# A change to a kernel

A Trainium2 kernel in Tile. Each change is traced through the code before it is run; then its result is given, and at the end why.

## The inputs

From the reference program:

~~~python
D_MODEL = 1024
BATCH = 1
SEQ = 256
DEPTH = 2
GRID_W = 64
CTX_LEN = 256
EPS = 1e-6
F32 = jnp.float32
MLA_HEADS = 8
MLA_NOPE = 64
MLA_ROPE = 32
MLA_V = 64
MLA_Q_LORA = 256
MLA_KV_LORA = 128
ROPE_NF = MLA_ROPE // 4
ROPE_BASE = 10000.0
Q_BLOCK = 128
HY_CH = 512
HY_ORDER = 2
HY_BANDS = 16
HY_EMB_DIM = 1 + 2 * HY_BANDS
HY_FILTER_WIDTH = 64
HY_SIN_FREQ = 1.0
HY_DECAY_TARGET = 1e-2
HY_FAST_DECAY = 0.3
HY_SLOW_DECAY = 1.5
HY_MIN_DECAY = math.log(HY_DECAY_TARGET) / HY_SLOW_DECAY
HY_MAX_DECAY = math.log(HY_DECAY_TARGET) / HY_FAST_DECAY
AB_IN = MLA_Q_LORA + MLA_KV_LORA + MLA_ROPE + (HY_ORDER + 1) * HY_CH
AB_OUT = MLA_HEADS * MLA_V + HY_CH
HG_EXPAND = 128
HG_HEADS = D_MODEL // HG_EXPAND
HG_WIDTH = HG_HEADS * HG_EXPAND
HG_CHUNK = 64
FFN_HIDDEN = 2816
N_EVEN = (DEPTH + 1) // 2
N_ODD = DEPTH // 2
kernel_name = 'hybrid_mla_hyena_hgrn2_prefix_dit'
~~~

The reference program's inputs, by name, type and shape:

~~~text
x: float32 [1, 256, 1024]
c: float32 [1, 1024]
ctx: float32 [1, 256, 1024]
c_ctx: float32 [1024]
mod_w: float32 [2, 1024, 6144]
mod_b: float32 [2, 6144]
norm1_g: float32 [2, 1024]
norm2_g: float32 [2, 1024]
ffn_w_up: float32 [2, 1024, 5632]
ffn_conv_w: float32 [2, 3, 5632]
ffn_conv_b: float32 [2, 5632]
ffn_w_down: float32 [2, 2816, 1024]
ab_w_in: float32 [1, 1024, 1952]
mla_q_norm_g: float32 [1, 256]
mla_w_q_b: float32 [1, 256, 768]
mla_kv_norm_g: float32 [1, 128]
mla_w_kv_b: float32 [1, 128, 1024]
hy_conv_w: float32 [1, 3, 1536]
hy_conv_b: float32 [1, 1536]
hy_w1: float32 [1, 33, 64]
hy_b1: float32 [1, 64]
hy_w2: float32 [1, 64, 64]
hy_b2: float32 [1, 64]
hy_w3: float32 [1, 64, 2048]
hy_bias: float32 [1, 2, 512]
ab_w_out: float32 [1, 1024, 1024]
hg_w_in: float32 [1, 1024, 5120]
hg_lb_logits: float32 [2, 2, 1024]
hg_norm_g: float32 [1, 128]
hg_w_out: float32 [1, 1024, 1024]
final_norm_g: float32 [1024]
~~~

## The kernel

This version passes the check below. Parts that the changes do not touch are left out, as marked.

~~~python
import math
from contextlib import ExitStack, contextmanager
import numpy as np
import concourse.bass as bass
import concourse.tile as tile
from concourse import mybir
F32 = mybir.dt.float32
F32R = mybir.dt.float32r
U8 = mybir.dt.uint8
AF = mybir.ActivationFunctionType
ALU = mybir.AluOpType
AX = mybir.AxisListType
PSUM = bass.MemoryType.PSUM
D = 1024
SEQ = 256
HID = 2816
NHB = HID // 128
EPS = 1e-6
def constants():
# ... lines 20 to 22 left out
    tp = np.arange(128)
# ... lines 24 to 41 left out
    rows = SEQ // 64
# ... lines 43 to 81 left out
GSB = 2
ENG = dict(pn=(0, 1, 0, 0), pt=(0, 0, 1, 0), q=1, kv=(1, 1), es=1, uh=0, po=1, pr=2, c1=0, zl=0, zh=2, hwh=1, hwl=2, am=(0, 0), sd=(0, 0), ov=1)
class Kern:
    def __init__(self, ctx, tc, A, out):
        self.tc, self.nc, self.A, self.out = tc, tc.nc, A, out
# ... lines 87 to 92 left out
        self.modb = "sc"
        self.tags, self.nmm = ["mm"], 0
    def pool(self, name, side="left"):
        return self.tc.tile_pool(name=name, bufs=1, side=side, reuse_waits="tile")
# ... lines 97 to 108 left out
    def cp(self, e, dst, src):
        return self.nc.scalar.copy(dst, src) if e == 1 else self.tt(e).tensor_copy(dst, src)
    def mul_s(self, e, dst, src, k):
        if e == 1:
            return self.nc.scalar.mul(dst, src, k)
        return self.tt(e).tensor_scalar(dst, src, k, None, op0=ALU.mult)
    def bank(self, tag):
        return self.ps.tile([128, 512], F32, tag=tag, bufs=self.nbank[tag], name=tag)
    def mmps(self):
        self.nmm += 1
        return self.bank(self.tags[self.nmm % len(self.tags)])
    def tpps(self):
        return self.bank("tp")
    def load_raw(self, W, kb0, nkb, c0, n):
        pool, bufs = self.wp, self.RB
        if self.rawp:
            self.nraw += 1
            if self.nraw % (self.RB + self.rawp[1]) >= self.RB:
                pool, bufs = self.rawp
        raw = pool.tile([128, 2048], F32, tag="raw", bufs=bufs, name="raw")
        v = raw[:, : nkb * n].rearrange("p (k n) -> p k n", k=nkb)
        dma = self.nc.sync.dma_start(
            out=v, in_=W[kb0 * 128 : (kb0 + nkb) * 128, c0 : c0 + n].rearrange("(k p) n -> p k n", p=128)
        )
        self.raw_dma = dma.ins
        return v
    def split_w(self, v, pool=None):
        nc = self.nc
        k, n = v.shape[1], v.shape[2]
        pool = pool or self.wp
        bufs = self.HB if pool is self.wp else self.hb
        hi = pool.tile([128, 1024], F32R, tag="hi", bufs=bufs, name="hi")
        lo = pool.tile([128, 1024], F32R, tag="lo", bufs=bufs, name="lo")
        hv = hi[:, : k * n].rearrange("p (k n) -> p k n", k=k)
        lv = lo[:, : k * n].rearrange("p (k n) -> p k n", k=k)
        nc.scalar.copy(hv, v)
        nc.vector.tensor_tensor(lv, v, hv.bitcast(F32), op=ALU.subtract)
        return hv, lv
    def mm3(self, ps, l, r, start, stop):
        mm = self.nc.tensor.matmul
        mm(ps, lhsT=l[0], rhs=r[0], start=start, stop=False)
        mm(ps, lhsT=l[0], rhs=r[1], start=False, stop=False)
        return mm(ps, lhsT=l[1], rhs=r[0], start=False, stop=stop)
# ... lines 152 to 157 left out
    def gemm_b(self, actf, kbs, tiles, W, wkb0, c0, n, evac, last=1, behind=()):
# ... lines 159 to 163 left out
        for g in groups:
            parts = []
            with self.after(behind if g is not groups[0] else ()):
                for c, m in g:
                    raw = self.load_raw(W, wkb0 + c, m, c0, n)
# ... lines 169 to 179 left out
    def setup(self):
        nc, A, const = self.nc, self.A, self.const
        ncol = sum(k for _, k in COLS)
        self.ones = const.tile([128, 128], F32R, name="ones")
        self.ident = const.tile([128, 128], F32, name="ident")
# ... lines 185 to 187 left out
        self.ah = const.tile([128, 8, 512], F32R, name="ah")
        self.al = const.tile([128, 8, 512], F32R, name="al")
# ... lines 190 to 196 left out
    def cv(self, name, i, n=1):
        o = OFF[name] + i
        return self.colt[:, o : o + n]
    def mod_chunk(self, layer, part, half):
        self.mod_finish(self.mod_row(layer, part, half), layer, part, half)
    def mod_row(self, layer, part, half):
        nc = self.nc
        c0 = part * D + half * 512
        ps = self.bank(self.modb)
        W = self.A["mod_w"][layer]
        ops = []
        for h in range(4):
            raw = self.modp.tile([128, 2, 512], F32, tag="mraw", bufs=self.MB, name="mraw")
            self.mod_dma = nc.sync.dma_start(out=raw, in_=W[h * 256 : h * 256 + 256, c0 : c0 + 512].rearrange("(k p) n -> p k n", p=128)).ins
            ops += [(self.cs[:, 2 * h + k, :], raw[:, k, :]) for k in range(2)]
        for n, (l, r) in enumerate(ops):
            j = n % 4
            pe = nc.tensor.matmul(ps[32 * j : 32 * j + 32, :], lhsT=l, rhs=r, start=(n < 4), stop=(n >= len(ops) - 4),
                                  tile_position=(0, 32 * j))
        self.mod_pe = pe.ins
        row = self.modp.tile([128, 512], F32, tag="modrow", bufs=1, name="modrow")
        nc.scalar.copy(row, ps)
        return row
    def mod_finish(self, row, layer, part, half):
        nc = self.nc
        pc = self.bank(self.modb)
        for b in range(4):
            pe = nc.tensor.transpose(pc[:, self.tok(b)], row[:, self.tok(b)], self.ident)
        self.mod_pe = pe.ins
        dst = self.modc[:, layer, part, half * 4 : half * 4 + 4, :]
        bias = self.cv("mod_b", layer * 48 + part * 8 + half * 4, 4).unsqueeze(2).broadcast_to((128, 4, 2))
        nc.vector.tensor_reduce(dst, pc.rearrange("p (b j r) -> p b r j", b=4, j=4)[:, :, 0:2, :], axis=AX.X, op=ALU.add)
        nc.vector.tensor_tensor(dst, dst, bias, op=ALU.add)
        if part in (1, 4):
            gname = "norm1_g" if part == 1 else "norm2_g"
            gc = self.cv(gname, layer * 8 + half * 4, 4).unsqueeze(2).broadcast_to((128, 4, 2))
            sc = self.scal[:, layer, part // 3, half * 4 : half * 4 + 4, :]
            nc.vector.scalar_tensor_tensor(sc, dst, 1.0, gc, op0=ALU.add, op1=ALU.mult)
    def mod_vec(self, layer, part, half, seqs):
        nc = self.nc
        c0 = part * D + half * 512
        W = self.A["mod_w"][layer]
        acc = [self.modp.tile([128, 512], F32, tag="macc", bufs=2, name="macc") for s in seqs]
        for h in range(4):
            raw = self.modp.tile([128, 2, 512], F32, tag="mraw", bufs=self.MB, name="mraw")
            nc.sync.dma_start(out=raw, in_=W[h * 256 : h * 256 + 256, c0 : c0 + 512].rearrange("(k p) n -> p k n", p=128))
            for k in range(2):
                for s in seqs:
                    c, w = self.cs[:, 2 * h + k, s : s + 1], raw[:, k, :]
                    if h == 0 and k == 0:
                        nc.vector.tensor_scalar(acc[s], w, c, None, op0=ALU.mult)
                    else:
                        nc.vector.scalar_tensor_tensor(acc[s], w, c, acc[s], op0=ALU.mult, op1=ALU.add)
        for s in seqs:
            pc = self.bank(self.modb)
            for b in range(4):
                nc.tensor.transpose(pc[:, self.tok(b)], acc[s][:, self.tok(b)], self.ident)
            dst = self.modc[:, layer, part, half * 4 : half * 4 + 4, s]
            nc.vector.tensor_reduce(dst, pc.rearrange("p (b r) -> p b r", b=4), axis=AX.X, op=ALU.add)
            nc.vector.tensor_tensor(dst, dst, self.cv("mod_b", layer * 48 + part * 8 + half * 4, 4), op=ALU.add)
            if part in (1, 4):
                gc = self.cv("norm1_g" if part == 1 else "norm2_g", layer * 8 + half * 4, 4)
                nc.vector.scalar_tensor_tensor(self.scal[:, layer, part // 3, half * 4 : half * 4 + 4, s], dst, 1.0, gc,
                                               op0=ALU.add, op1=ALU.mult)
    def gate_rows(self, pool, G, layer, part, seqs, parts=None, tag=("gdg", 1), e=2):
# ... lines 262 to 264 left out
        one = self.ident.unsqueeze(1).broadcast_to((128, 4, 128))
# ... lines 266 to 311 left out
    def modulate(self, pool, xns, s, layer, which, kps=range(4)):
        nc = self.nc
        for kp in kps:
            tp = self.tpps()
# ... lines 316 to 321 left out
            for b in range(2):
                k = 2 * kp + b
                act = nc.scalar.activation(h[:, b, :], tp[:, b * 256 : b * 256 + 256], AF.Identity,
                                     scale=self.scal[:, layer, which, k, s : s + 1],
                                     bias=self.modc[:, layer, 3 * which, k, s : s + 1])
# ... lines 327 to 331 left out
    def tile_mod(self, pool, xn, t, layer, which, q):
        nc = self.nc
        tp = self.tpps()
# ... lines 335 to 337 left out
        for k in range(4):
            self.mod_act = nc.scalar.activation(h[:, k, :], tp[:, self.tok(k)], AF.Identity,
                                                scale=self.scal[:, layer, which, q + k, 0:1],
                                                bias=self.modc[:, layer, 3 * which, q + k, 0:1]).ins
# ... lines 342 to 348 left out
    def after(self, anchors):
        with ExitStack() as st:
            for a in anchors:
                st.enter_context(self.tc.issue_after(a))
            yield
# ... lines 354 to 372 left out
    def conv3(self, y, ps, nseq, w, b):
        nc = self.nc
        nc.scalar.activation(y, ps, AF.Identity, scale=w[1], bias=b)
        yv = y.rearrange("p (s t) -> p s t", s=nseq)
        pv = ps.rearrange("p (s t) -> p s t", s=nseq)
        nc.vector.scalar_tensor_tensor(yv[:, :, 1:], pv[:, :, : SEQ - 1], w[0], yv[:, :, 1:], op0=ALU.mult, op1=ALU.add)
        nc.vector.scalar_tensor_tensor(yv[:, :, : SEQ - 1], pv[:, :, 1:], w[2], yv[:, :, : SEQ - 1], op0=ALU.mult, op1=ALU.add)
    def ffn_load(self, layer, b0):
        W = self.A["ffn_w_up"][layer]
# ... lines 382 to 389 left out
    def ffn(self, pool, gpool, layer, nseq, G, fillers, sss, first=None, behind=(), ahead={}):
        nc, A = self.nc, self.A
# ... lines 392 to 399 left out
        for p0, p1 in parts:
            for b0 in range(p0, p1, 2):
# ... lines 402 to 404 left out
                for sp in range(spl):
                    for b in (b0, b0 + 1):
                        o = (b - b0) * 128
                        for kind, r in ((0, rg), (1, rv)):
                            if sp == 0:
                                if (b, kind) in ps:
                                    continue
                                if (b, kind) not in wt:
                                    with self.after(behind if b0 == 0 else ()):
                                        wt[b, kind] = self.split_w(r[:, :, o : o + 128])
                                ps[b, kind] = self.mmps()
                            h, l = wt[b, kind]
                            c = slice(sp * w, sp * w + w)
                            for k in range(8):
                                self.mm3(ps[b, kind][:, c], (h[:, k, :], l[:, k, :]),
                                         (self.ah[:, k, c], self.al[:, k, c]), k == 0, k == 7)
                        if sp == spl - 1:
                            ys = []
                            for kind in range(2):
                                y = pool.tile([128, ntok], F32, tag=f"y{kind}", bufs=2, name="y")
                                blk = kind * 22 + b
                                self.conv3(y, ps[b, kind][:, :ntok], nseq, [cw(0, blk), cw(1, blk), cw(2, blk)],
                                           self.cv("ffn_conv_b", layer * 44 + blk))
                                ys.append(y)
                            nc.scalar.activation(ys[0], ys[0], AF.Silu)
                            nc.gpsimd.tensor_tensor(ys[1], ys[0], ys[1], op=ALU.mult)
                            nc.scalar.copy(gh[:, b - p0, :], ys[1])
                            nc.vector.tensor_tensor(gl[:, b - p0, :], ys[1], gh[:, b - p0, :].bitcast(F32), op=ALU.subtract)
                if fillers:
                    fillers.pop(0)()
            gt = lambda kb, t: (gh[:, kb, t * 128 : t * 128 + 128], gl[:, kb, t * 128 : t * 128 + 128])
            mkres = self.resid(gpool, G, sss if p1 == NHB else None)
            for c in range(2):
                self.gemm_b(gt, list(range(p1 - p0)), tiles, Wd, p0, c * 512, 512, mkres(c),
                            last=2 if (c == 1 and p1 == NHB) else 1)
                if fillers:
                    fillers.pop(0)()
    def sin_reduced(self, pool, out, ps, bias):
        nc = self.nc
        n = ps.shape[1]
        C1, C2, C3 = 6.28125, 0.0019350051879882812, 3.019916e-07
# ... lines 446 to 448 left out
        nc.vector.tensor_scalar(a, ps, bias, None, op0=ALU.add)
        nc.vector.tensor_scalar(k, a, 1.0 / (2.0 * math.pi), MAGIC, op0=ALU.mult, op1=ALU.add)
        nc.vector.tensor_scalar(k, k, -MAGIC, None, op0=ALU.add)
        for c in (C1, C2, C3):
# ... lines 453 to 455 left out
    def spec_features(self, tmp):
        nc, A = self.nc, self.A
# ... lines 458 to 469 left out
        ps = self.tpps()
        nc.tensor.matmul(ps[:64, :256], lhsT=w1, rhs=z, start=True, stop=True)
        self.sin_reduced(tmp, a1, ps[:64, :256], b1)
        ps = self.tpps()
        nc.tensor.matmul(ps[:64, :256], lhsT=w2, rhs=a1, start=True, stop=True)
        self.sin_reduced(tmp, a2[:64, :], ps[:64, :256], b2)
        ps = self.tpps()
        for _ in range(5):
            nc.tensor.matmul(ps[:, :256], lhsT=self.cs[:, 0:4, :], rhs=self.cs[:, :, :], start=True, stop=True)
        nc.sync.dma_start(out=self.ident, in_=A["ident"])
        self.spec_in = (a2, w3)
    def spec_tables(self, sp, tmp):
        nc, A = self.nc, self.A
# ... lines 483 to 487 left out
    def spec_order(self, o, kp, tmp):
        nc, A = self.nc, self.A
# ... lines 490 to 493 left out
        for par in range(2):
            hf = tmp.tile([128, 512], F32, tag="hf", bufs=1, name="hf")
            hb = tmp.tile([128, 512], F32, tag="hb", bufs=1, name="hb")
            for d, h in ((0, hf), (1, hb)):
                pp = self.mmps()
# ... lines 499 to 503 left out
            p = tmp.tile([128, 512], F32, tag="hp", bufs=2, name="hp")
            m = tmp.tile([128, 512], F32, tag="hmn", bufs=2, name="hmn")
            nc.vector.tensor_tensor(p, hf, hb, op=ALU.add)
            nc.gpsimd.tensor_tensor(m, hf, hb, op=ALU.subtract)
            pm.append((p, m))
        for ri in range(2):
            E, O = self.mmps(), self.mmps()
            nc.tensor.matmul(E, lhsT=self.dft[:, ri, :], rhs=pm[0][ri], start=True, stop=True)
            nc.tensor.matmul(O, lhsT=self.dft[:, 2 + ri, :], rhs=pm[1][ri], start=True, stop=True)
            es = tmp.tile([128, 512], F32, tag="es", bufs=1, name="es")
            nc.scalar.copy(es, E)
            nc.vector.tensor_tensor(self.K[o][:, ri, :], es, O, op=ALU.add)
            nc.vector.tensor_tensor(self.K[o][:, 2 + ri, :], es, O, op=ALU.subtract)
    def long_conv(self, pool, src, s, o, hf, evac, dve=0):
        nc = self.nc
        tp = self.bank("cv")
        for par in range(2):
            for c in range(2):
                sv = src[:, 2 * hf + c, s * 256 : s * 256 + 256].rearrange("p (t two) -> p two t", two=2)[:, par, :]
                nc.tensor.transpose(tp[:, par * 256 + c * 128 : par * 256 + c * 128 + 128], sv, self.ident)
        uh = pool.tile([128, 512], F32R, tag="uh", bufs=1, name="uh")
# ... lines 525 to 530 stand in the diff
                self.mm3(P[:, ri * 256 : ri * 256 + 256], [d[:, b, :] for d in self.dftr], (uh[:, x], ul[:, x]), True, True)
        es = pool.tile([128, 512], F32, tag="uw", bufs=2, name="es")
        self.cp(ENG["es"], es, E)
        am = [pool.tile([128, 512], F32, tag=f"ua{x}", bufs=1, name="ua") for x in range(2)]
        nc.vector.tensor_tensor(am[0], es, O, op=ALU.add)
        nc.vector.tensor_tensor(am[1], es, O, op=ALU.subtract)
        K = self.K[o]
        sd = []
        for x in range(2):
            eng = nc.vector if x < dve else nc.gpsimd
            a = am[x]
            av = a.rearrange("p (r c) -> p r c", r=2)
            t = pool.tile([128, 512], F32, tag="uw", bufs=2, name="ut1")
            k0 = K[:, 2 * x : 2 * x + 2, hf * 256 : hf * 256 + 256]
            k1 = self.fap(K[:, 2 * x + 1, hf * 256 : hf * 256 + 1], 0, [[-512, 2], [1, 256]])
            eng.tensor_tensor(t.rearrange("p (r c) -> p r c", r=2), av, k0, op=ALU.mult)
            eng.tensor_tensor(av, av, k1, op=ALU.mult)
            eng.tensor_tensor(t[:, :256], t[:, :256], t[:, 256:], op=ALU.subtract)
            eng.tensor_tensor(t[:, 256:], a[:, :256], a[:, 256:], op=ALU.add)
# ... lines 550 to 555 stand in the diff
            for par in range(2):
                for ri in range(2):
# ... lines 558 to 563 stand in the diff
        nc = self.nc
        sh = pool.tile([96, 256], F32, tag="rsh", bufs=1, name="rsh")[64:96, :]
        nc.vector.stream_shuffle(sh, v, [i ^ 8 for i in range(32)])
        nc.vector.tensor_tensor(sh, sh, self.rope_t[64:96, 1, :], op=ALU.mult)
        nc.vector.tensor_tensor(v, v, self.rope_t[64:96, 0, :], op=ALU.mult)
        nc.vector.tensor_tensor(v, v, sh, op=ALU.add)
    def tok(self, t):
        return slice(t * 128, t * 128 + 128)
    def mla_z(self, pool, behind):
        nc, A = self.nc, self.A
# ... lines 574 to 576 left out
        def evac(t, ps):
            z = pool.tile([128, 416], F32, tag="zq", bufs=4, name="zq")
            nc.vector.tensor_copy(z, ps[:, :416])
            nc.scalar.activation(sq, z[:, :256], AF.Square, accum_out=ss[:, t : t + 1])
            nc.scalar.activation(sq[:, :128], z[:, 256:384], AF.Square, accum_out=ss[:, 4 + t : 5 + t])
            zq[t] = z
        self.gemm_b(self.act_t, list(range(8)), [0, 1, 2, 3], A["ab_w_in"][0], 0, 0, 416, evac, behind=behind)
        self.zq, self.mss = zq, ss
    def mla_first(self, mp, pool):
        nc, A = self.nc, self.A
# ... lines 587 to 594 left out
        for b in range(3):
            tp = self.tpps()
            for t in range(4):
                nc.tensor.transpose(tp[:, self.tok(t)], zq[t][:, b * 128 : b * 128 + 128], self.ident)
            tmp = pool.tile([128, 512], F32, tag="ztmp", bufs=1, name="ztmp")
            g = self.cv("mla_q_norm_g", b) if b < 2 else self.cv("mla_kv_norm_g", 0)
            nc.scalar.mul(tmp, tp, g)
            nc.vector.tensor_copy(self.zh[:, b, :], tmp)
            nc.vector.tensor_tensor(self.zl[:, b, :], tmp, self.zh[:, b, :].bitcast(F32), op=ALU.subtract)
        tp = self.tpps()
        for t in range(4):
            nc.tensor.transpose(tp[:96, self.tok(t)], zq[t][:, 320:416], self.ident)
        self.kt = [mp.tile([96, 512], F32, name=f"kt{i}") for i in range(3)]
        kr = self.kt[0][64:96, :]
        nc.scalar.copy(kr, tp[64:96, :])
        self.rope(pool, kr[:, 0:256])
        for i in (1, 2):
            nc.scalar.copy(self.kt[i][64:96, :], kr)
        r = self.load_raw(A["mla_w_kv_b"][0], 0, 1, 0, 1024)
        kvh, kvl = self.split_w(r)
# ... lines 615 to 617 left out
        for t in range(4):
            ps = self.mmps()
            self.mm3(ps.rearrange("p (h c) -> p h c", h=8), (self.zh[:, 2, self.tok(t)], self.zl[:, 2, self.tok(t)]),
                     (vw(kvh), vw(kvl)), True, True)
            self.cp(ENG["ov"], self.v[:, t, :], ps)
    def head_weights(self, pool, hp):
        nc, A = self.nc, self.A
        raw = pool.tile([128, 512], F32, tag="hraw", bufs=1, name="hraw")
        nc.sync.dma_start(out=raw[:, :384].rearrange("p (k n) -> p k n", k=2),
                          in_=A["mla_w_q_b"][0][:, hp * 192 : hp * 192 + 192].rearrange("(k p) n -> p k n", p=128))
        nc.sync.dma_start(out=raw[:, 384:].rearrange("p (h c) -> p h c", h=2),
                          in_=A["mla_w_kv_b"][0][:, hp * 256 : hp * 256 + 256].rearrange("p (h c) -> p h c", h=2)[:, :, :64])
        h = pool.tile([128, 512], F32R, tag="hwh", bufs=1, name="hwh")
        l = pool.tile([128, 512], F32R, tag="hwl", bufs=1, name="hwl")
# ... lines 632 to 638 stand in the diff
        ps = self.bank("sc")
        qbh, qbl = [w[:, :384].rearrange("p (k n) -> p k n", k=2) for w in self.hw]
        kvh, kvl = [w[:, 384:] for w in self.hw]
        for k in range(2):
            c = slice((h % 2) * 96, (h % 2) * 96 + 96)
            self.mm3(ps[:96, :], (qbh[:, k, c], qbl[:, k, c]), (self.zh[:, k, :], self.zl[:, k, :]), k == 0, k == 1)
        q = pool.tile([96, 512], F32, tag="q", bufs=2, name="q")
        self.mul_s(ENG["q"], q, ps[:96, :], 1.0 / math.sqrt(96.0))
        self.rope(pool, q[64:96, 0:256])
        if h % 2 == 0:
            ps = self.bank("sc")
# ... lines 650 to 676 stand in the diff
        for s in range(2):
            nj = 4 if s == 0 else 2
            for j in range(nj):
                for i in range(2):
                    h = 2 * b + i
                    nc.tensor.matmul(po[64 * i : 64 * i + 64, s * 256 : s * 256 + 256],
                                     lhsT=self.v[:, 4 - nj + j, h * 64 : h * 64 + 64], rhs=self.pt[i][s][:, j, :],
                                     start=(j == 0), stop=(j == nj - 1), tile_position=(0, 64 * i))
        if direct:
            self.mla_out(b, po)
        else:
            self.cp(ENG["po"], self.o[:, b, :], po)
    def mla_out(self, b, src=None):
        nc = self.nc
        src = self.o[:, b, :] if src is None else src
# ... lines 692 to 708 stand in the diff
            self.nc.sync.dma_start(out=self.x[:, 2 * s : 2 * s + 2, :],
                                   in_=self.A[name][0].rearrange("(t p) d -> p t d", p=128))
    def layer0(self):
        nc, A, tc = self.nc, self.A, self.tc
        with ExitStack() as lc:
            sp = lc.enter_context(self.pool("hysp"))
            vrx = ExitStack()
            with self.banks("start", mm=4, tp=2, sc=2):
                hctx, rctx = ExitStack(), ExitStack()
                k0 = rctx.enter_context(self.pool("k0", "right"))
                s2x = ExitStack()
                s2 = s2x.enter_context(self.pool("spec"))
                with self.pool("n1", "right") as np_, self.pool("start", "right") as st:
                    self.modp, self.MB = st, 8
                    self.spec_features(s2)
                    nc.scalar.activation(self.cs[:, :, 0], self.cv("c", 0, 8), AF.Silu)
                    nc.scalar.activation(self.cs[:, :, 1], self.cv("c_ctx", 0, 8), AF.Silu)
# ... lines 726 to 728 left out
                    self.mod_chunk(0, 0, 0)
                    self.load_x()
                    self.mod_chunk(0, 1, 0)
                    sss = [self.new_ss() for _ in range(4)]
# ... lines 733 to 736 left out
                    rowc = self.mod_row(0, 0, 1)
# ... lines 738 to 740 left out
                    self.mod_finish(rowc, 0, 0, 1)
                    self.mod_chunk(0, 1, 1)
# ... lines 743 to 746 left out
                m1 = m1x.enter_context(self.pool("mla1", "right"))
                self.rope_t = sp.tile([96, 2, 256], F32, name="rope_t")
                with self.after([self.mod_dma]):
                    nc.sync.dma_start(out=self.rope_t[64:96].rearrange("p a b -> p (a b)"), in_=A["rope"])
                    nc.sync.dma_start(out=self.colt[:, NC0:], in_=A["cols1"])
                nc.gpsimd.tensor_scalar(self.ones, self.ident, 0.0, 1.0, op0=ALU.mult, op1=ALU.add)
# ... lines 753 to 756 left out
                s2x.close()
                vxp = lc.enter_context(self.pool("vx"))
                vx = [vxp.tile([128, 4, 512], F32, tag=f"vx{i}", bufs=1, name=f"vx{i}") for i in range(2)]
                hp = hctx.enter_context(self.pool("hyc"))
                mctx = ExitStack()
                mp = mctx.enter_context(self.pool("mla"))
            with self.banks("attn", mm=2, sc=2, cv=2, tp=1, po=1):
                self.hy_proj(vx, 0, second)
                self.hy_proj(vx, 1)
                self.mla_first(mp, m1)
                self.lower_bounds(m1)
                self.mask = self.const.tile([128, 5, 32], U8, name="mask")
                mraw = m1.tile([128, 160], F32, name="mraw")
# ... lines 770 to 797 stand in the diff
                        hi = self.ah[:, 4 + 2 * hf : 6 + 2 * hf, s * 256 : s * 256 + 256]
                        lo = self.al[:, 4 + 2 * hf : 6 + 2 * hf, s * 256 : s * 256 + 256]
                        self.cp(ENG["zh"], hi, z)
                        self.tt(ENG["zl"]).tensor_tensor(lo, z, hi.bitcast(F32), op=ALU.subtract)
                mctx.close()
                hctx.close()
                lc.close()
            fb = ExitStack()
            fb.enter_context(self.banks("ffn0", mm=5, tp=2, sc=1))
            with self.pool("abo") as hp, self.pool("g1") as g1p:
                G = g1p.tile([128, 2, D], F32, name="G1")
                self.modb = "sc"
                self.load_x()
                self.gate_rows(g1p, G, 0, 2, (0, 1), None, ("gdg", 2), 0)
                vrx.close()
                sss = [self.new_ss() for _ in range(4)]
                mk = self.resid(hp, G)
# ... lines 815 to 818 left out
                mk = self.resid(hp, G, sss)
                w = [self.half_weights(0, A["ab_w_out"][0], c, hp) for c in range(2)]
                n2 = vrx.enter_context(self.pool("n2", "right"))
                E = mybir.EngineType
                xn = []
                with tc.manual_schedule(engines={E.PE, E.DVE, E.Activation}):
                    for i in range(8):
# ... lines 826 to 829 left out
                        if i in (2, 4):
                            xn.append(self.normed(n2, sss[i // 2 - 1], i // 2 - 1))
# ... lines 832 to 834 left out
                with self.after(s0):
                    self.norm_mod(n2, sss, (1,), 0, 1)
                vrx.close()
        with fb:
            with self.pool("ffn0") as fp, self.pool("ffn0g") as fg:
                self.modp, self.MB = fp, 4
                G = fg.tile([128, 2, D], F32, name="G2")
                self.rawp, self.nraw = (fg, 1), -1
                def first_gate(h):
                    with self.after(norm):
                        self.mod_vec(0, 5, h, (0, 1))
                norm = self.anchors
                fl = [lambda h=h: first_gate(h) for h in range(2)]
                fl += [lambda p=p, h=h: self.mod_vec(1, p, h, (0, 1) if p < 2 else (0,)) for p in range(6) for h in range(2)]
                h1 = fl[1]
                fl[1] = lambda: (h1(), self.gate_rows(fg, G, 0, 5, (0, 1)))
                self.sss = [self.new_ss() for _ in range(4)]
# ... lines 852 to 854 left out
    def half_weights(self, kb0, W, c, pool=None):
        raw = self.load_raw(W, kb0, 4, c * 512, 512)
        return [self.split_w(raw[:, s : s + 2, :], pool) for s in (0, 2)]
    def gemm_half(self, kb0, w, t, evac):
        ps = self.mmps()
        for k in range(4):
            h, l = w[k // 2]
            self.mm3(ps, self.act_t(kb0 + k, t), (h[:, k % 2, :], l[:, k % 2, :]), k == 0, k == 3)
# ... lines 863 to 868 left out
    def lower_bounds(self, pool):
        nc = self.nc
        lg = self.cv("hg_lb_logits", 0, 32).rearrange("p (d r) -> p d r", d=2)
# ... lines 872 to 876 left out
        nc.scalar.activation(e, e, AF.Exp)
        nc.vector.tensor_tensor(m, e[:, 0, :], e[:, 1, :], op=ALU.add)
        nc.vector.reciprocal(m, m)
# ... lines 880 to 884 left out
    def gla_proj(self, pool, hp, behind=((), (), (), ())):
        nc, A = self.nc, self.A
        W = A["hg_w_in"][0]
        pq = self.mmps()
        raw = self.load_raw(W, 0, 8, hp * 256, 256)
        for i in range(2):
            with self.after(behind[i]):
                h, l = self.split_w(raw[:, :, i * 128 : i * 128 + 128])
            for k in range(8):
                self.mm3(pq[:, i * 256 : i * 256 + 256], (h[:, k, :], l[:, k, :]),
                         (self.ah[:, k, :256], self.al[:, k, :256]), k == 0, k == 7)
# ... lines 896 to 900 left out
        K = pool.tile([128, 2, 2, 512], F32, tag="gK", bufs=2, name="gK")
        for d in range(2):
            raw = self.load_raw(W, 0, 8, (1 + d) * D + hp * 256, 256)
            for i in range(2):
                with self.after(behind[2 + i] if d == 0 else ()):
                    h, l = self.split_w(raw[:, :, i * 128 : i * 128 + 128])
                ps = self.mmps()
                for k in range(8):
                    self.mm3(ps, (h[:, k, :], l[:, k, :]), (self.ah[:, k, :], self.al[:, k, :]), k == 0, k == 7)
                hd = 2 * hp + i
# ... lines 911 to 917 left out
    def gla_chain(self, pool, q, F, K):
# ... lines 919 to 945 left out
        for lv in range(8):
# ... lines 947 to 961 left out
            elif lv < 7:
                if lv == 5:
                    pa = self.bank("ga")
                    pv = pa.rearrange("p (j c) -> p j c", j=4)
# ... lines 966 to 980 left out
            else:
# ... lines 982 to 985 left out
                X = pool.tile([128, 4, 128], F32, tag="gX", bufs=2, name="gX")
# ... lines 987 to 1004 left out
    def gla_state(self, pool, hp, K):
        nc = self.nc
        pS = self.bank("ga")
        for i in range(2):
            tp = self.tpps()
# ... lines 1010 to 1012 left out
            kt = pool.tile([128, 4, 128], F32, tag="gkt", bufs=2, name="gkt")
# ... lines 1014 to 1019 left out
        S = pool.tile([128, 4, 128], F32, tag="gS", bufs=GSB, name="gS")
        nc.scalar.copy(S.rearrange("p a b -> p (a b)"), pS)
        return S
    def gla_out(self, pool, hp, att, X, Q, K, S=None, later=False):
        nc = self.nc
        S = self.gla_state(pool, hp, K) if S is None else S
        po = self.bank("ga")
        for i in range(2):
            hd = 2 * hp + i
            vc = slice(hd * 128, hd * 128 + 128)
            for t in range(2):
                j = 2 * i + t
                o = po[:, self.tok(j)]
                mm = nc.tensor.matmul
# ... lines 1034 to 1048 left out
    def gla_turn(self, hp, os_):
        nc = self.nc
        tp = self.tpps()
# ... lines 1052 to 1054 left out
    def layer1(self, g4):
        nc, A = self.nc, self.A
        W = A["hg_w_in"][0]
        with ExitStack() as bk:
# ... lines 1059 to 1061 left out
            with self.pool("hg") as hg:
# ... lines 1063 to 1068 left out
                def gate(c):
                    raw = self.load_raw(W, 0, 8, 4 * D + c * 256, 256)
# ... lines 1071 to 1080 left out
                def gated(c, sg):
                    sv = sg.rearrange("p (a b) -> p a b", a=2)
                    nc.vector.tensor_tensor(sv, sv, self.oT[:, 2 * c : 2 * c + 2, :], op=ALU.mult)
                    hi, lo = self.ah[:, 2 * c : 2 * c + 2, 256:512], self.al[:, 2 * c : 2 * c + 2, 256:512]
                    nc.scalar.copy(hi, sv)
                    nc.vector.tensor_tensor(lo, sv, hi.bitcast(F32), op=ALU.subtract)
                def out_weights(kbs, pool=None):
                    w = {}
                    for kb in kbs[::2]:
                        raw = self.load_raw(A["hg_w_out"][0], kb, 2, 0, D)
                        for i in range(2):
                            w[kb + i] = self.split_w(raw[:, i : i + 1, :], pool)
                    return w
                def part_out(acc, w, order):
                    for k, j in order:
                        c = slice(j // 2 * 512, j // 2 * 512 + 512)
                        h, l = w[k]
                        self.mm3(acc[j], self.act_t(k, j % 2 + 2), (h[:, 0, c], l[:, 0, c]), k == 0, k == 7)
                self.modb = "ga"
                G = hg.tile([128, 1, D], F32, name="G3")
                self.gate_cols(G, 1, 2)
                with self.pool("gla") as gp:
                    pr = self.gla_proj(gp, 0, ((), (), self.anch[0], self.anch[1]))
                    ch = self.gla_chain(gp, *pr)
                    values(0)
                    pr = self.gla_proj(gp, 1)
                    self.gla_out(gp, 0, *ch)
                    ch = self.gla_chain(gp, *pr)
                    pr = self.gla_proj(gp, 2)
                    self.gla_out(gp, 1, *ch)
                    ch2 = self.gla_chain(gp, *pr)
                    pr = self.gla_proj(gp, 3)
                    ch3 = self.gla_chain(gp, *pr)
                    values(1)
                    S = [self.gla_state(gp, 2, ch2[3]), self.gla_state(gp, 3, ch3[3])]
                    self.gla_out(gp, 2, *ch2, S[0])
                    o3 = self.gla_out(gp, 3, *ch3, S[1], True)
# ... lines 1118 to 1120 left out
                    acc = [self.mmps() for _ in range(4)]
                    w = out_weights([0, 1, 2, 3])
                    with self.tc.manual_schedule(engines={mybir.EngineType.PE}):
# ... lines 1124 to 1127 left out
                with self.pool("hgo") as hgo:
                    kbs = [4, 5, 6, 7]
                    sss = [self.new_ss() for _ in range(2)]
                    mk = self.resid(hgo, G, sss)
                    g4p = g4.enter_context(self.pool("g4", "right"))
# ... lines 1133 to 1135 left out
                    E = mybir.EngineType
                    with self.tc.manual_schedule(engines={E.PE, E.DVE, E.Activation}):
# ... lines 1138 to 1143 left out
                        def split(b, kind):
                            wt[b, kind] = self.split_w(raws[kind][:, :, b * 128 : b * 128 + 128])
                        out = lambda t, c: part_out(acc, w, [(k, 2 * c + t) for k in kbs])
                        res = lambda t, c: mk(c)(t, acc[2 * c + t])
                        split(0, 0)
                        split(0, 1)
# ... lines 1150 to 1163 left out
                        def block(kind, t):
                            if t == 0:
                                ps[0, kind] = self.mmps()
                            h, l = wt[0, kind]
                            for k in range(8):
                                self.mm3(ps[0, kind][:, self.tok(t)], (h[:, k, :], l[:, k, :]), self.act_t(k, t), k == 0, k == 7)
# ... lines 1170 to 1172 left out
                        split(1, 0)
# ... lines 1174 to 1179 left out
                        split(1, 1)
# ... lines 1181 to 1183 left out
                self.tags = ["mm"] * 4 + ["ga"] * 2
            with self.pool("ffn1") as fp:
                fg = fp.tile([128, D], F32, name="fg")
                nc.scalar.dma_start(out=fg, in_=A["final_norm_g"].partition_broadcast(128))
                sss = [self.new_ss() for _ in range(2)]
# ... lines 1189 to 1199 left out
                    nc.scalar.mul(x0, x0, r)
                    nc.scalar.dma_start(out=self.out[t * 128 : t * 128 + 128, :512], in_=x0)
                    nc.vector.scalar_tensor_tensor(x1, x1, r, fg[:, 512:], op0=ALU.mult, op1=ALU.mult)
                    nc.sync.dma_start(out=self.out[t * 128 : t * 128 + 128, 512:], in_=x1)
    def run(self):
        self.XN = 4
# ... lines 1206 to 1216 stand in the diff
            self.layer1(g4)
def build(tc, A, out):
    with ExitStack() as ctx:
        Kern(ctx, tc, A, out).run()
_INS = ["x", "ctx", "mod_w", "mod_b", "ffn_w_up", "ffn_w_down", "ab_w_in", "mla_w_q_b", "mla_w_kv_b", "hy_w3", "hy_bias",
        "ab_w_out", "hg_w_in", "hg_w_out", "final_norm_g"]
def kernel(**inputs):
# ... lines 1224 to 1226 left out
    arrays, A = {}, {}
    for name, a in host(inputs).items():
        arrays[f"in_{name}_dram"] = a
        A[name] = nc.dram_tensor(f"in_{name}_dram", a.shape, mybir.dt.from_np(a.dtype), kind="ExternalInput").ap()
# ... lines 1231 to 1235 left out
~~~

## The check

Each version is built for the chip and then run in the instruction-level simulator with its race detector on. The run must end, and the outputs must be finite and agree with the reference within bounds. A version can fail by a data race, a semaphore race, a deadlock, NaN or inf, wrong values, a read of memory that it has not written, or a refusal by the build. The simulator fills memory that was never written with NaN and refuses most reads of bytes that still belong to an earlier tile. Tile gives a tile its slot at its first write; tiles of one tag take their slots in the order in which the code first writes them, while other ready work may be reordered; a deadlock over slots is found when the kernel is built.

## Change 1, to the kernel above

~~~diff
--- before.py
+++ after.py
@@ -525,6 +525,7 @@
         ul = pool.tile([128, 512], F32R, tag="ul", bufs=1, name="ul")
         self.cp(ENG["uh"], uh, tp)
         nc.vector.tensor_tensor(ul, tp, uh.bitcast(F32), op=ALU.subtract)
+        yield
         E, O = self.bank("cv"), self.bank("cv")
         for ri in range(2):
             for P, b, x in ((E, ri, slice(0, 256)), (O, 2 + ri, slice(256, 512))):
@@ -550,6 +551,7 @@
             sd.append(t)
         self.tt(ENG["sd"][0]).tensor_tensor(am[0], sd[0], sd[1], op=ALU.add)
         self.tt(ENG["sd"][1]).tensor_tensor(am[1], sd[0], sd[1], op=ALU.subtract)
+        yield
         ps = self.bank("cv")
         pv = ps.rearrange("p (c r t) -> p c r t", c=2, r=2)
         for c in range(2):
@@ -558,6 +560,7 @@
                     nc.tensor.matmul(pv[:, c, par, :], lhsT=am[par][:, ri * 256 + c * 128 : ri * 256 + c * 128 + 128],
                                      rhs=self.dft[:, 4 + 2 * par + ri, :], start=(ri == 0), stop=(ri == 1))
         evac(pv)
+        yield
     def conv_dst(self, v, s, hf):
         return v[:, 2 * hf : 2 * hf + 2, s * 256 : s * 256 + 256].rearrange("p c (t two) -> p c two t", two=2)
     def rope(self, pool, v):
@@ -632,7 +635,7 @@
         self.cp(ENG["hwh"], h, raw)
         self.tt(ENG["hwl"]).tensor_tensor(l, raw, h.bitcast(F32), op=ALU.subtract)
         self.hw = (h, l)
-    def mla_head(self, pool, h):
+    def head_proj(self, pool, h):
         nc = self.nc
         if h % 2 == 0:
             self.head_weights(pool, h // 2)
@@ -650,27 +653,34 @@
             self.mm3(ps, (kvh, kvl), (self.zh[:, 2, :], self.zl[:, 2, :]), True, True)
             for i in range(2):
                 self.cp(ENG["kv"][i], self.kt[(h + i) % 3][:64, :], ps[64 * i : 64 * i + 64, :])
-        k = self.kt[h % 3]
         sums = pool.tile([128, 4], F32, tag="sums", bufs=2, name="sums")
         ri = pool.tile([128, 4], F32, tag="ri", bufs=2, name="ri")
         ptx = pool.tile([128, 4, 256], F32, tag="ptx", bufs=self.PT, name="ptx")
         ptc = pool.tile([128, 2, 256], F32, tag="ptc", bufs=self.PT, name="ptc")
-        for t in range(4):
-            c0, n = (0, 512) if t < 2 else (256, 256)
-            sc = self.bank("sc")
-            nc.tensor.matmul(sc[:, :n], lhsT=q[:, self.tok(t)], rhs=k[:, c0 : c0 + n], start=True, stop=True)
-            nm = pool.tile([128, 1], F32, tag="nm", bufs=4, name="nm")
-            nc.vector.tensor_reduce(nm, sc[:, :n], axis=AX.X, op=ALU.max, negate=True)
-            p = pool.tile([128, 512], F32, tag="p", bufs=2, name="p")
-            nc.scalar.activation(p[:, :n], sc[:, :n], AF.Exp, bias=nm, accum_out=sums[:, t : t + 1])
-            nc.vector.reciprocal(ri[:, t : t + 1], sums[:, t : t + 1])
-            self.mul_s(ENG["pn"][t], p[:, :n], p[:, :n], ri[:, t : t + 1])
-            tp = self.tpps()
-            for j in range(n // 128):
-                nc.tensor.transpose(tp[:, j * 128 : j * 128 + 128], p[:, j * 128 : j * 128 + 128], self.ident)
-            dst = (ptx if t < 2 else ptc)[:, :, (t % 2) * 128 : (t % 2) * 128 + 128]
-            self.cp(ENG["pt"][t], dst, tp[:, :n].rearrange("p (j c) -> p j c", c=128))
+        self.head[h] = q, sums, ri, (ptx, ptc), [None] * 4
         self.pt[h % 2] = (ptx, ptc)
+    def head_scores(self, pool, h, t):
+        nc = self.nc
+        q, sums, ri, _, ps = self.head[h]
+        c0, n = (0, 512) if t < 2 else (256, 256)
+        sc = self.bank("sc")
+        nc.tensor.matmul(sc[:, :n], lhsT=q[:, self.tok(t)], rhs=self.kt[h % 3][:, c0 : c0 + n], start=True, stop=True)
+        nm = pool.tile([128, 1], F32, tag="nm", bufs=4, name="nm")
+        nc.vector.tensor_reduce(nm, sc[:, :n], axis=AX.X, op=ALU.max, negate=True)
+        p = pool.tile([128, n], F32, tag=f"p{n}", bufs=2, name="p")
+        nc.scalar.activation(p, sc[:, :n], AF.Exp, bias=nm, accum_out=sums[:, t : t + 1])
+        nc.vector.reciprocal(ri[:, t : t + 1], sums[:, t : t + 1])
+        self.mul_s(ENG["pn"][t], p, p, ri[:, t : t + 1])
+        ps[t] = p
+    def head_turn(self, h, t):
+        nc = self.nc
+        _, _, _, pt, ps = self.head[h]
+        n = 512 if t < 2 else 256
+        tp = self.tpps()
+        for j in range(n // 128):
+            nc.tensor.transpose(tp[:, j * 128 : j * 128 + 128], ps[t][:, j * 128 : j * 128 + 128], self.ident)
+        dst = pt[t // 2][:, :, (t % 2) * 128 : (t % 2) * 128 + 128]
+        self.cp(ENG["pt"][t], dst, tp[:, :n].rearrange("p (j c) -> p j c", c=128))
     def mla_pv(self, b, direct):
         nc = self.nc
         po = self.bank("po")
@@ -692,17 +702,25 @@
         nc.scalar.copy(self.ah[:, b, :], src)
         nc.vector.tensor_tensor(self.al[:, b, :], src, self.ah[:, b, :].bitcast(F32), op=ALU.subtract)
     def hy_proj(self, vx, c, behind=()):
+        for step in self.hy_steps(vx, c, behind):
+            step()
+    def hy_steps(self, vx, c, behind=()):
         nc, A = self.nc, self.A
-        raw = self.load_raw(A["ab_w_in"][0], 0, 8, 416 + c * 256, 256)
-        for i in range(2):
+        st = {}
+        def step(i, k):
             b = 2 * c + i
-            with self.after(behind):
-                h, l = self.split_w(raw[:, :, i * 128 : i * 128 + 128])
-            ps = self.mmps()
-            for k in range(8):
-                self.mm3(ps, (h[:, k, :], l[:, k, :]), (self.ah[:, k, :], self.al[:, k, :]), k == 0, k == 7)
-            self.conv3(vx[b // 4][:, b % 4, :], ps, 2, [self.cv("hy_conv_w", tap * 12 + b) for tap in range(3)],
-                       self.cv("hy_conv_b", b))
+            if i == 0 and k == 0:
+                st["raw"] = self.load_raw(A["ab_w_in"][0], 0, 8, 416 + c * 256, 256)
+            if k == 0:
+                with self.after(behind):
+                    st["w"] = self.split_w(st["raw"][:, :, i * 128 : i * 128 + 128])
+                st["ps"] = self.mmps()
+            (h, l), ps = st["w"], st["ps"]
+            self.mm3(ps, (h[:, k, :], l[:, k, :]), (self.ah[:, k, :], self.al[:, k, :]), k == 0, k == 7)
+            if k == 7:
+                self.conv3(vx[b // 4][:, b % 4, :], ps, 2, [self.cv("hy_conv_w", tap * 12 + b) for tap in range(3)],
+                           self.cv("hy_conv_b", b))
+        return [lambda i=i, k=k: step(i, k) for i in range(2) for k in range(8)]
     def load_x(self):
         self.x = self.const.tile([128, 4, D], F32, tag="xo", bufs=1, name="x")
         for s, name in ((0, "x"), (1, "ctx")):
@@ -770,28 +788,86 @@
                 nc.sync.dma_start(out=mraw, in_=A["mask"])
                 nc.gpsimd.tensor_copy(self.mask.rearrange("p a b -> p (a b)"), mraw)
                 m1x.close()
-                def conv1(s, hf, dve=0):
-                    self.long_conv(hp, vx[0], s, 0, hf, lambda pv: self.cp(ENG["c1"], self.conv_dst(vx[0], s, hf), pv), dve)
-                def conv2(s, hf, dve=0):
+                def conv1(s, hf, dve):
+                    return self.long_conv(hp, vx[0], s, 0, hf, lambda pv: self.cp(ENG["c1"], self.conv_dst(vx[0], s, hf), pv), dve)
+                def conv2(s, hf):
                     def ev(pv):
                         x2 = self.conv_dst(vx[2], s, hf)
                         nc.vector.tensor_tensor(x2, pv, x2, op=ALU.mult)
-                    self.long_conv(hp, vx[1], s, 1, hf, ev, dve)
-                def hy(c):
-                    if c == 4:
-                        rctx.close()
-                        vx.append(vxp.tile([128, 4, 512], F32, tag="vx0", bufs=1, name="vx2"))
-                        self.modp, self.MB = vrx.enter_context(self.pool("modab", "right")), 2
-                        self.modb = "mm"
-                    self.hy_proj(vx, c)
+                    return self.long_conv(hp, vx[1], s, 1, hf, ev)
                 def prod(hf):
                     x1, y1 = vx[1][:, 2 * hf : 2 * hf + 2, :], vx[0][:, 2 * hf : 2 * hf + 2, :]
                     self.tt(ENG["pr"]).tensor_tensor(x1, x1, y1, op=ALU.mult)
-                with self.pool("mla2") as m2:
-                    for op, *a in self.ORDER:
-                        {"H": lambda h: self.mla_head(m2, h), "c1": conv1, "c2": conv2, "hy": hy, "pr": prod,
-                         "pv": self.mla_pv, "mo": self.mla_out, "mod": self.mod_chunk,
-                         "modv": lambda *p: self.mod_vec(*p, (0, 1))}[op](*a)
+                def third():
+                    rctx.close()
+                    vx.append(vxp.tile([128, 4, 512], F32, tag="vx0", bufs=1, name="vx2"))
+                    self.modp, self.MB = vrx.enter_context(self.pool("modab", "right")), 2
+                    self.modb = "mm"
+                    fill.extend(self.hy_steps(vx, 4) + self.hy_steps(vx, 5))
+                def mods(*chunks):
+                    for c in chunks:
+                        rows = []
+                        fill.append(lambda c=c, rows=rows: rows.append(self.mod_row(*c)))
+                        fill.append(lambda c=c, rows=rows: self.mod_finish(rows[0], *c))
+                fill = self.hy_steps(vx, 2) + self.hy_steps(vx, 3)
+                convs = [lambda: conv1(1, 0, 2), lambda: conv1(0, 0, 1), lambda: conv1(0, 1, 1), lambda: conv1(1, 1, 1),
+                         lambda: conv2(1, 0), lambda: conv2(0, 0), lambda: conv2(1, 1), lambda: conv2(0, 1)]
+                live = {}
+                def run(n):
+                    for _ in range(min(n, len(fill))):
+                        fill.pop(0)()
+                def do(ops):
+                    for o in ops.split():
+                        if o[0] == "f":
+                            run(int(o[1:]))
+                        elif o[0] == "v":
+                            self.mla_pv(int(o[1:]), int(o[1:]) > 1)
+                        elif o[0] == "p":
+                            prod(int(o[1:]))
+                        elif o == "third":
+                            third()
+                        else:
+                            c = int(o[1:])
+                            if o[0] == "A":
+                                live[c] = convs[c]()
+                            next(live[c])
+                def slot(m2, h, one, two, three, last):
+                    S, T = (lambda t: self.head_scores(m2, h, t)), (lambda t: self.head_turn(h, t))
+                    S(0)
+                    S(1)
+                    do(one)
+                    S(2)
+                    do("f1")
+                    S(3)
+                    if h < 7:
+                        self.head_proj(m2, h + 1)
+                    do(two)
+                    T(0)
+                    do(three)
+                    T(1)
+                    do("f1")
+                    T(2)
+                    do("f1")
+                    T(3)
+                    do(last)
+                self.head = {}
+                with self.pool("mla2") as m2, tc.manual_schedule(engines={mybir.EngineType.PE}):
+                    do("A0")
+                    self.head_proj(m2, 0)
+                    do("f3 B0 f2 A1")
+                    slot(m2, 0, "f2", "f2", "C0", "f2 B1 A2")
+                    slot(m2, 1, "f2", "f1", "C1", "p0 B2 A3")
+                    slot(m2, 2, "v0 f1", "f1", "C2", "B3")
+                    slot(m2, 3, "f2", "f2", "f1", "C3 p1 third A4 f2 B4 f4")
+                    slot(m2, 4, "v1 f2 A5", "f2", "f1", "f4 C4 B5")
+                    slot(m2, 5, "f2 A6", "f2", "f1", "f6 C5 B6")
+                    mods((0, 2, 0), (0, 3, 1), (0, 4, 1), (0, 3, 0), (0, 4, 0), (0, 2, 1))
+                    slot(m2, 6, "v2 f1 A7", "f1", "f1", "C6 B7")
+                    slot(m2, 7, "f1", "f1", "f1", "f1 C7")
+                    do("v3")
+                    self.mla_out(1)
+                    self.mla_out(0)
+                    do("f20")
                 for hf in range(2):
                     for s in range(2):
                         z = vx[2][:, 2 * hf : 2 * hf + 2, s * 256 : s * 256 + 256]
@@ -1206,11 +1282,6 @@
         self.PT = 2
         self.pt = [None, None]
         self.anch = {}
-        self.ORDER = [("c1", 1, 0, 2), ("c1", 0, 0, 1), ("H", 0), ("hy", 2), ("c1", 0, 1, 1), ("H", 1), ("pv", 0, False), ("hy", 3),
-                      ("H", 2), ("c1", 1, 1, 1), ("pr", 1), ("pr", 0), ("H", 3), ("hy", 4), ("hy", 5), ("pv", 1, False), ("H", 4),
-                      ("H", 5), ("c2", 1, 0, 0), ("pv", 2, True), ("c2", 1, 1, 0), ("c2", 0, 0, 1), ("mod", 0, 2, 0), ("c2", 0, 1, 0),
-                      ("H", 6), ("H", 7), ("pv", 3, True), ("mod", 0, 3, 1), ("mo", 1), ("mo", 0), ("mod", 0, 4, 1), ("mod", 0, 3, 0),
-                      ("mod", 0, 4, 0), ("mod", 0, 2, 1)]
         self.setup()
         self.layer0()
         with ExitStack() as g4:
~~~

### Trace

1. The hunks in order.
- `long_conv` gains three `yield`s, making stages A (tp, uh, ul), B (E, O, es, ua0/ua1, uw) and C (ps, evac). Tags: cv (2 banks), uh, ul, ua0, ua1 (1 slot each), uw (2).
- `mla_head` splits into `head_proj`, `head_scores` and `head_turn`. Tag "p" becomes p512 and p256, 2 slots each.
- `hy_proj` becomes 16 steps per chunk, on tags raw, hi, lo, mm (2 banks).
- ORDER gives way to a hand-written order under `manual_schedule(engines={PE})`. Touched: vx0, vx1, kt, ptx/ptc (`self.PT = 2`), ah/al, modrow, mraw.
- ORDER is deleted.

2. Generators. A creates the generator and calls `next` once; B and C call it once each. Three yields meet three calls, so no StopIteration is raised and `evac(pv)` is traced in C. All eight convs get A, B and C.

3. One-slot conv tags. Order: A0 B0 A1 C0 B1 A2 C1 B2 A3 C2 B3 C3 A4 B4 A5 C4 B5 A6 C5 B6 A7 C6 B7 C7. Every A(n+1) rewrites uh/ul after B(n), their reader. Every B(n+1) rewrites ua0/ua1 after C(n), whose matmuls read `am[par]`. The cv tiles (tp, E, O, ps) are released by vector or scalar work inside their own stage, and none of it needs a later PE instruction. No cycle forms here.

4. Fill count. 32 steps exist at first. Prologue: 3+2 = 5. Each slot adds three fixed `f1`. Slot 0: 2+2+2+3 = 9, total 14. Slot 1: `one` 2, f1, `two` 1, f1, f1 = 6, total 20, and only then `"p0 B2 A3"`.

5. Does `p0` read vx[1] before it is written? prod(0) reads `vx[1][:, 0:2, :]`, blocks b = 4, 5, written by conv3 of chunk 2 at steps 8 and 16. Step 16 runs in slot 1's `one`. It reads `vx[0][:, 0:2, :]`, overwritten by conv1(1,0) at C0 and conv1(0,0) at C1; C1 is slot 1's `three`. Both come first.

6. `p1`. Slot 2: 1+1+1+1+1 = 5, total 25. Slot 3: 2+1+2+1+1+1 = 8 requested, 7 remain, and `min(n, len(fill))` caps it. All 32 steps are done before `"C3 p1 third"`, so blocks 6 and 7 are written. C2 and C3 precede p1. The last read of vx[0] is p1, and `third` allocates vx2 in tag vx0 afterwards; its first write, conv3 of chunk 4, is later still.

7. vx[2] against conv2's evac. `third` adds 32 steps. Slot 3's end takes 6. Slot 4: 2+1+2+1+1+1 = 8, total 14, then `f4` gives 18 before C4. C4 is conv2(1,0) and reads blocks 0 and 1 of vx[2], complete at step 16. Slot 5: 2+1+2+1+1+1 = 8, total 26, `f6` gives 32. C5 needs blocks 0, 1; C6 and C7 need blocks 2, 3, complete at step 32. Sources: A4, A5 read vx[1] blocks 0, 1 after p0; A6, A7 read blocks 2, 3 after p1.

8. ah/al overwrite. Hy steps read `self.ah[:, k, :]` for k = 0..7, and `mla_out` overwrites blocks 0..3. `v0` and `v1` have `direct` False and write self.o. `v2` is the first direct one, in slot 6, after step 32. `mla_out(1)` and `mla_out(0)` come at the end. No hy matmul sees attention output in place of activations.

9. `self.pt` binding. `head_proj(h+1)` sets `self.pt[(h+1) % 2]` inside slot h, after S(3). `v0` runs in slot 2's `one`: pt[0] is still head 0 and pt[1] head 1, since head_proj(2) ran in slot 1.

10. Step 9 is wrong, and its last clause shows it. `if h < 7: self.head_proj(m2, h + 1)` in slot 1 calls head_proj(2), which executes `self.pt[h % 2] = (ptx, ptc)` with h = 2. So when `"v0 f1"` runs in slot 2, `self.pt[0]` holds head 2's tiles. `mla_pv(0)` reads `rhs=self.pt[i][s][:, j, :]` with i = 0, which is head 2's ptx. That tile is written only by `head_turn(2, t)`, and T(0) of slot 2 comes after `do(one)`. The first matmul of v0 (s = 0, j = 0, i = 0) reads a tile with no write traced before it. The same holds for v1 (head 4's tiles) and v2 (head 6's); v3 sees heads 6 and 7 and is right.

11. Could the read be ordered behind a write? In traced order it precedes every write to that tile, so there is no read-after-write edge; head_turn(2, 0) becomes a later write. Head 0's ptx now has writers and no reader. With 2 slots, head 2's ptx can only take a slot that head 0 or 1 used, so whatever address the read gets holds an earlier tile's bytes, which the simulator refuses. A tile gets its slot at its first write; what the builder does with a read traced before any write, the Trainium skill does not say. The opening lines of `mla_pv` are printed, `nc = self.nc` and `po = self.bank("po")`, then the loop, and nothing rebinds `self.pt` from `self.head`.

12. kt rotation. head_proj(2) in slot 1 writes kt[2] and kt[0]; head 0's scores are finished and head 1's, on kt[1], were traced before. head_proj(4) in slot 3 writes kt[1], kt[2]; heads 1 and 2 are done. Sound.

13. q, sums, ri have 2 slots: head h+1's q is written while head h's is already fully read by S(3). p512 holds t = 0, 1 and p256 t = 2, 3, released by T(0..3) in the same slot. Space grows by 2 × 1 KiB; the total cannot be formed.

14. sc banks. S0, S1, S2, S3 and head_proj's one or two tiles each free after exp or copy, with no later PE dependency. mm: one hy accumulator is open at a time; `mod_row` and `mod_finish` use mm only after step 32. Twelve mod steps: slot 6 runs 6, slot 7 requests 7, so all finish; modrow's single slot alternates row and finish.

15. Weighing. The fill counts, conv stages and rotations all close. The fault in step 10 is certain on every schedule: `v0` in slot 2 reads head 2's ptx and ptc before `head_turn(2, ·)` writes them. A refusal at build is possible but rests on unstated builder behaviour. The forecast is a read of memory not yet written under that tile, met ahead of any NaN or wrong value.

Verdict before the run: it reads memory that it has not written, or goes out of bounds (chance of passing: 4 in 100).

### Result

The version read memory that it had not written, or went out of bounds.

~~~text
RuntimeError: Attempt to read data for sbuf tensor ptx_1204 (id: 210) accessed memory that's potentially conflicting with
  - ptx_903 (line 658, 
~~~

## Trying a fix

Step 10 of the trace found this fault: the read of `ptx_1204`, refused as conflicting with `ptx_903` (line 658), fits `mla_pv` reading a later head's tile through `self.pt[i]`. The message is cut after "line 658,". The repair selects tiles by absolute head, for every pair.

~~~diff
--- before.py
+++ after.py
@@ -691,5 +691,5 @@
                     h = 2 * b + i
                     nc.tensor.matmul(po[64 * i : 64 * i + 64, s * 256 : s * 256 + 256],
-                                     lhsT=self.v[:, 4 - nj + j, h * 64 : h * 64 + 64], rhs=self.pt[i][s][:, j, :],
+                                     lhsT=self.v[:, 4 - nj + j, h * 64 : h * 64 + 64], rhs=self.head[h][3][s][:, j, :],
                                      start=(j == 0), stop=(j == nj - 1), tile_position=(0, 64 * i))
         if direct:
~~~

`self.head[h][3]` keeps each head's own `(ptx, ptc)`, so v0 to v3 read tiles already filled by `head_turn`. Two slots per tag still suffice: v0, v1 and v2 precede T(0) of heads 2, 4 and 6. No tile is added. The new risk is the restored wait of those turns on the earlier pair's matmuls, which the PE order meets. A second fault in the left-out lines remains possible, but the printed rotations close. Chance of passing: 87 in 100.

The patched version passed the check.

The pass confirms that choosing tiles by `self.head[h][3]` cures the read, and that two slots per tag, the `PE` order and the space suffice in the simulator; the patched version was not run on a chip. The wait that the try calls restored is the ordinary reuse of a slot after its last reader. Nothing of the change is given up. The binding could instead move into `head_turn`; `self.pt[h % 2] = (ptx, ptc)` now has no printed reader.

## Why change 1 failed

The deciding rule is the simulator's: it refuses most reads of bytes that still belong to an earlier tile, this matmul's read in `mla_pv` among them. The starting kernel had the same binding line, but ORDER placed `("pv", 0, False)` after `("H", 1)` and before `("H", 2)`, and each later pair likewise.

Harm on a chip is unsettled: head 2's tile may reuse head 0's slot and so hold the wanted bytes, but whether that read is ordered after head 0's writes is not shown.

The trace in hindsight. Step 10 decided it, by the right cause. Step 9 is false: "pt[0] is still head 0", which step 10 corrected. The fill counts of steps 4, 6, 7 and 14 recount correctly (5, 14, 20, 25, 32; 6, 14, 18, 26, 32; 6 and 7).

The result settles the doubt of steps 11 and 15: the build accepts a read traced before any write, and the simulator refuses it. The message confirms the earlier `ptx` of step 11 without naming its head. Step 13 could not form the space total, which the accepted build settles. The patched version passed with the conv stages, fill counts and rotations untouched, so no second fault showed.

To carry over. When a function is split and its first part is called one iteration early, list every shared binding it assigns, such as `self.pt[h % 2]`. At each reader's place in the traced order, check which tile the name holds and whether that tile has been written.
